# A change to a kernel

A Trainium2 kernel in raw Bass. Each change is traced through the code before it is run; then its result is given, and at the end why.

## The inputs

From the reference program:

~~~python
D_MODEL = 1024
BATCH = 1
SEQ = 512
DEPTH = 1
D_CONV = 1024
CONV_K = 31
D_RNN = 1280
LRU_HEADS = 16
LRU_BLOCK = D_RNN // LRU_HEADS
LRU_CONV_K = 4
LRU_C = 8.0
D_FF = ((int(math.ceil(8 * D_MODEL / 3)) + 255) // 256) * 256
IN_SPLITS = (2 * D_CONV, D_RNN, D_RNN, D_MODEL, D_MODEL)
D_IN = sum(IN_SPLITS)
EPS = 1e-6
D_FF_2 = 2816
N_MOD = 9
GLA_HEADS = 4
GLA_DK = D_MODEL // 2
GLA_DV = D_MODEL
GLA_HK = GLA_DK // GLA_HEADS
GLA_HV = GLA_DV // GLA_HEADS
GLA_RANK = 16
GLA_TAU = 16.0
GLA_CHUNK = 64
FOX_HEADS = 16
FOX_HD = D_MODEL // FOX_HEADS
FOX_W = FOX_HEADS * FOX_HD
Q_BLOCK = 128
SPLITS = (GLA_DK, GLA_DK, GLA_DV, GLA_RANK, GLA_DV, FOX_W, FOX_W, FOX_W, FOX_HEADS, D_MODEL, D_MODEL)
IN_COLS = 2 * GLA_DK + 2 * GLA_DV + GLA_RANK + 3 * FOX_W + FOX_HEADS + 2 * D_MODEL
_drawn_inputs = setup_inputs
def setup_inputs(seed=0):
    out = dict(first_inputs(seed))
    for name, value in second_inputs(seed + 1).items():
        if name != "x":
            out[name + "_2"] = value
    return out
def setup_inputs(seed=0):
    import zlib
    import numpy as np
    out = dict(_drawn_inputs(seed))
    spreads = {}
    factors = {'norm1_g': 4.742,
     'b_in': 2.683,
     'conv_dw_b': 10.443,
     'conv_ln_g': 28.54,
     'conv_ln_b': 29.64,
     'conv_b_out': 20.989,
     'lru_conv_b': 3.307,
     'lru_ba': 29.467,
     'lru_bx': 25.29,
     'norm2_g': 11.569,
     'norm_f_g': 2.668,
     'g_post_2': 3.064,
     'b_a_2': 4.912,
     'b_f_2': 52.408,
     'g_gla_2': 64.879,
     'w_pb_2': 4.3}
    for name, (base, spread) in spreads.items():
        noise = np.random.default_rng([zlib.crc32(name.encode()), seed]).standard_normal(out[name].shape)
        drawn = base * np.exp(spread * noise) if base else spread * noise
        out[name] = __import__('jax').numpy.asarray(drawn.astype(out[name].dtype))
    for name, factor in factors.items():
        out[name] = (out[name] * factor).astype(out[name].dtype)
    return out
~~~

## The kernel

This version passes the check below. Parts that the changes do not touch are left out, as marked.

~~~python
from contextlib import ExitStack
import concourse.bass as bass
from concourse import mybir
F32 = mybir.dt.float32
F32R = mybir.dt.float32r
I32 = mybir.dt.int32
U8 = mybir.dt.uint8
ACT = mybir.ActivationFunctionType
ALU = mybir.AluOpType
AX_X = mybir.AxisListType.X
ds = bass.ds
P = 128
T = 512
D = 1024
KD = D // P
D_RNN = 1280
KR = D_RNN // P
HEADS_LRU, LRU_BLOCK = 16, 80
TAPS, LTAPS = 31, 4
FF = 2816
FA, FB = 12, 10
PAD, LPAD = TAPS - 1, LTAPS - 1
EPS = 1e-6
GLA_HEADS, GLA_V = 4, 256
FOX_HEADS, FOX_HD = 16, 64
TAU = 16.0
# ... lines 27 to 33 left out
def make_plan():
# ... lines 35 to 41 left out
    for name, panels, tiles in order:
# ... lines 43 to 46 left out
    p, t, panels, tiles = plan["rv"]
# ... lines 48 to 56 left out
COLS = {}
# ... lines 58 to 64 left out
    NCOLS += _c
FILL_A = {n: 8 * i for i, n in enumerate(["h1", "u2", "hf1", "hf2", "hmix2", "ob", "hf3"])}
FILL_B = {}
_b = 0
for _n, _c in [("xb", 10), ("yb", 10), ("mix", 8), ("ffn1a", FA), ("ffn1b", FB), ("ffn2a", FA), ("ffn2b", FB), ("oa", 8),
# ... lines 70 to 76 stand in the diff
    GLA_IN += [f"k{_l}", f"q{_l}"] + (["d2"] if _l == 1 else []) + ([f"d{_l + 2}"] if _l < 6 else ["do"] if _l == 6 else [])
GLA_IN += [f"x{_n}" for _n in range(6)] + ["kd", "y"]
GLA_EXP = []
for _l in range(2, 8):
    GLA_EXP += [f"ef{_l}", f"es{_l}"]
GLA_EXP += ["eo", "ao"] + [f"sq{_n}" for _n in range(4)] + [f"on{_n}" for _n in range(4)]
GLA_MM = [f"m{_l}" for _l in range(8)] + ["o0", "o1", "pv0", "pv1"]
GLA_CP = ["ms"] + [f"c{_l}" for _l in range(8)] + ["ao"]
def build(nc, stream, ada, xT, cols_d, consts_d, masks_d, wa2_d, out, spill_ga, spill_gb, spill_rv):
    ctx = ExitStack()
    with ctx:
        def sb(name, shape, dt=F32):
            return ctx.enter_context(nc.sbuf_tensor(name, shape, dt))
        def sem(name):
            return ctx.enter_context(nc.semaphore(name))
# ... lines 92 to 98 left out
        U_ST, X_ST = PAD + T, LPAD + T
        XR0 = (KD + 1) * U_ST
        X0 = XR0 + (KR + 1) * X_ST
        S0 = X0 + KR * T
        G_END = S0 + 9 * T
        G = sb("G", [P, G_END])
        sq = sb("sq", [P, 2, T])
        tmp = sb("tmp", [P, 2, T])
        cols = sb("cols", [P, NCOLS])
        consts = sb("consts", [P, 2, P])
        ones = sb("ones", [P, P])
        masks = sb("masks", [P, 8, P], U8)
        small = sb("small", [P, 8, 16])
        mods = sb("mods", [P, 72])
        derived = sb("derived", [P, 7, 8])
# ... lines 114 to 119 left out
        def col(name, k):
            at, n = COLS[name]
            return cols[:, at + k:at + k + 1] if isinstance(k, int) else cols[:, ds(k + at, 1)]
        def tiles(at, n):
            return G[:, at:at + n * T].rearrange("p (n t) -> p n t", t=T)
        X = tiles(X0, KD)
        U = G[:, 0:XR0].rearrange("p (n t) -> p n t", t=U_ST)
        XR = G[:, XR0:X0].rearrange("p (n t) -> p n t", t=X_ST)
# ... lines 128 to 131 left out
        Y = tiles(0, KD)
        STG = [sq[:, 0, :], sq[:, 1, :]]
        ADA = G[:, 0:ADA_SLOTS * D].rearrange("p (n t) -> p n t", t=D)
        ADA_SUM = G[:, KD * T + 2 * D:KD * T + 3 * D]
        SIL = tiles(KD * T + 3 * D, 2)
        QK = tiles(0, 8)
        LA = tiles(8 * T, 4)
        QK_NEXT, LA_NEXT = tiles(0, 10), tiles(8 * T, 5)
        VA = G[:, 12 * T:20 * T].rearrange("p (n t) -> p n t", t=D)
        B0 = X0 + KD * T
        BC, KC, EE, EB, KQ, AD = (G[:, B0 + i * T:B0 + (i + 1) * T] for i in range(6))
        QX = G[:, B0 + 6 * T:B0 + 6 * T + 6 * P]
        AO = G[:, B0 + 6 * T + 6 * P:B0 + 6 * T + 12 * P]
        ON = G[:, B0 + 9 * T:B0 + 11 * T].rearrange("p (n t) -> p n t", t=GLA_V)
        LT = tiles(B0, 5)
        wa2 = G[0:16, B0 + 5 * T:B0 + 6 * T]
        RESET, LOW = sq[:, 0, :], sq[:, 1, :]
        E2 = [KC, EE]
        ONH = G[:, 0:8 * T].rearrange("p (h t e) -> p h t e", h=GLA_HEADS, e=GLA_V)
# ... lines 151 to 153 left out
        PR, PT = tiles(B0, 2), tiles(B0 + 2 * T, 2)
        FHL, FLO = b_lo[:, 9, :], b_lo[32:48, 10, :]
        GA2, GB2 = tiles(12 * T, KD), tiles(B0, KD)
        QH = [tiles(8 * T, 4)[:, 0:2, :], tiles(B0 + 4 * T, 4)[:, 0:2, :]]
        KH = [tiles(8 * T, 4)[:, 2:4, :], tiles(B0 + 4 * T, 4)[:, 2:4, :]]
        ROWS, FROWS = [slice(0, 64), slice(64, 128)], [slice(64, 96), slice(32, 64)]
        def gb2(m):
            return GB2[:, (m + 4) % 8, :]
# ... lines 162 to 169 stand in the diff
        ADA_ACC = pair[:, :]
        AUX, BCAST = bank[4], bank[5]
        A5 = [G[:, S0 + j * T:S0 + (j + 1) * T] for j in (6, 7, 8)] + [XR[:, KR, LPAD:X_ST], a5[:, :]]
        IG = [AUX[:, :], BCAST[:, :], G[:, S0 + 5 * T:S0 + 6 * T], sq[:, 0, :], sq[:, 1, :]]
        SQUARED, SCANNED = bank[6][:, :], bank[7][:, :]
        def conv_banks(m):
            return (AUX[:, :], BCAST[:, :]) if m in (1, 3) else (bank[6][:, :], bank[7][:, :])
# ... lines 177 to 182 left out
        a_val, a_hi_w, opa = sem("a_val"), sem("a_hi_w"), sem("opa")
# ... lines 184 to 186 left out
        ld_g2, ld_b2 = ([sem(f"ld_{n}2_{i}") for i in range(2)] for n in "gb")
        vchain = sem("vchain")
        achain = sem("achain")
        const_ready = sem("const_ready")
# ... lines 191 to 196 stand in the diff
        bc_ready = sem("bc_ready")
        x_ready = sem("x_ready")
        stage_out = [sem("stage_out0"), sem("stage_out1")]
        conv_done = sem("conv_done")
# ... lines 201 to 221 left out
            sem(f"fox_{n}") for n in ("nf", "s", "m", "p", "q", "t", "pt", "o"))
# ... lines 223 to 232 left out
            def next(self, ins):
                self.n += 1
                ins.then_inc(self.s, 1)
                self.eng.wait_ge(self.s, self.n if self.i is None else self.i * self.per + self.n)
# ... lines 237 to 257 left out
        def wait_evac(eng, name, i, j):
            t = tile_no(name, j)
            eng.wait_ge(evac[t % 4], i * per_turn(name)[1] + (t // 4 + 2))
# ... lines 261 to 266 left out
        def _(sp):
            def load(base, i, s, at=0):
                p = base + s
                sp.wait_ge(lo_done, i * 8 + (p + 1))
                src = stream[p + at] if isinstance(i, int) else stream[ds(i * 8 + (p + at), 1)].rearrange("a p c -> p (a c)")
# ... lines 272 to 300 left out
            for k in range(KD):
                sp.wait_ge(x_ready, X_FINAL + k + 1)
                sp.dma_start(out[:, k, :], X[:, k, :]).then_inc(out_done, 16)
            sp.wait_ge(out_done, 16 * KD)
        @block.gpsimd
        def _(pool):
# ... lines 307 to 310 left out
            def low_run(lo, hi):
                n = (hi - lo) // 8
                if n:
                    with pool.Fori(0, n) as i:
                        for s in range(8):
# ... lines 316 to 326 stand in the diff
                    pool.tensor_tensor(SQ_ACC, sq[:, 0, :], sq[:, 1, :], ALU.add).then_inc(sq_summed, 2)
                else:
                    pool.wait_ge(sq_summed, 8 * norm + k)
# ... lines 330 to 338 stand in the diff
                        low_run(at, to)
                        add_up(NORM[norm], k)
                        at = to
# ... lines 342 to 349 stand in the diff
                        low_run(at, to)
                        at = to
                        pool.wait_ge(conv_done, k + 1)
                        if k > 1:
                            pool.wait_ge(conv_added, k - 1)
                        pool.tensor_tensor(SQ_ACC, U[:, 0, PAD:U_ST] if k == 1 else SQ_ACC, U[:, k, PAD:U_ST], ALU.add)\
                            .then_inc(conv_added, 1)
            low_run(at, NPANELS)
        @block.scalar
        def _(act):
# ... lines 360 to 368 left out
            def tick(name, i, s, n=2):
                for x in range(s, s + n):
                    split(name, i, x + AHEAD)
            def square(norm, k, value):
# ... lines 373 to 380 stand in the diff
                        tick(name, 0, max(k - 4, 0), 1)
                    act.wait_ge(a_val, val + k + 1)
                    if shift is None:
                        act.activation(a_hi[:, k, :], tmp[:, k % 2, :], ACT.Copy).then_inc(a_hi_w, 1)
                    else:
                        act.activation(a_hi[:, k, :], tmp[:, k % 2, :], ACT.Identity, bias=shift(k)).then_inc(a_hi_w, 1)
            def packed_tick(name, m, K):
                lo, hi = -(-m * K // 4), -(-(m + 1) * K // 4)
# ... lines 389 to 396 left out
            def gates_turn(name, i, begun=0):
                for pr in range(2):
# ... lines 399 to 405 left out
                    act.activation(b_hi[:, ds(i * 2 + pr, 1), :].rearrange("p a t -> p (a t)"), tmp[:, pr, :],
                                   ACT.Copy).then_inc(b_hi_w, 1)
            def ffn_down(name, K, norm, copy):
                for m in range(KD):
                    packed_tick(name, m, K)
                    if copy:
                        wait_used(act, name, 0, ((m + 1) * K - 1) // 4)
                        act.activation(Y[:, m, :], bank_of(name, m)[:, :], ACT.Copy).then_inc(evac_of(name, m), 1)
# ... lines 414 to 419 stand in the diff
                ffn_gates(f"gu{n}b", FB // 2)
                ffn_down(f"dn{n}b", FB, norm, False)
            for j in range(4):
                act.dma_start(X[:, 2 * j:2 * j + 2, :], xT[:, 2 * j:2 * j + 2, :]).then_inc(ld_x[j], 16)
            act.dma_start(consts[:, :, :], consts_d).then_inc(ld_c, 16)
            act.dma_start(cols[:, :], cols_d).then_inc(ld_c, 16)
            act.dma_start(G[:, 0:8 * P], masks_d.rearrange("p a b -> p (a b)")).then_inc(ld_m, 16)
            act.wait_ge(const_ready, 1)
# ... lines 428 to 434 stand in the diff
            act.activation(small[:, 7, 0:8], cols[:, COLS["c_2"][0]:COLS["c_2"][0] + 8], ACT.Silu).then_inc(silc, 1)
            for s in range(AHEAD):
                split("win", 0, s)
            round_a("h1", 0, name="win")
            def begin_taps(m):
# ... lines 440 to 445 left out
                act.activation(odd, U[:, m + 1, 1:1 + T], ACT.Copy, scale=col("conv_dw_w", 8 + m)).then_inc(first_taps, 1)
            for i in range(4):
                for pr in range(2):
# ... lines 449 to 452 left out
                    wait_used(act, "win", i, 5 + 2 * pr)
                    wait_evac(act, "win", i, 2 * pr - 4)
# ... lines 455 to 547 left out
            for s in range(k_panels(KR, KD)):
                tick("lruo", 0, s, 1)
                if s == 1:
# ... lines 551 to 554 left out
                    act.dma_start(X[:, :, :], xT).then_inc(ld_x2, 16)
# ... lines 556 to 559 left out
                for k in {11: (0,), 12: (1,), 13: (2, 3), 14: (4,), 15: (5,), 16: (6, 7)}.get(s, ()):
                    act.wait_ge(a_val, 8 + k + 1)
                    act.activation(tmp[:, k % 2, :], tmp[:, k % 2, :], ACT.Silu, bias=col("conv_ln_b", k)).then_inc(u_silu, 1)
            for m in range(KD + 1):
                if m < KD:
                    tick("convo", 0, 2 * m)
                if m:
                    act.wait_ge(b_val, m)
                    act.activation(b_hi[:, m - 1, :], tmp[:, (m - 1) % 2, :], ACT.Copy).then_inc(b_hi_w, 1)
            for m in range(KD):
                tick("mix", 0, 2 * m)
                wait_evac(act, "mix", 0, m)
                square(NORM["n2"], m, X[:, m, :])
            round_a("hf1", 16, name="gu1a")
# ... lines 574 to 582 stand in the diff
                wait_used(act, "qka", t // 4, 4 + t % 4)
                act.activation(QK[:, t % 4 * 2 + t // 4, :], bank_of("qka", t)[:, :], ACT.Copy,
                               scale=float(P) ** -0.5 if t < 4 else 1.0).then_inc(evac_of("qka", t), 1)
            act.dma_start(wa2, wa2_d).then_inc(ld_w2, 16)
            tick("low", 0, 0)
            wait_used(act, "low", 0, 1)
            act.activation(LOW[0:16, :], AUX[0:16, :], ACT.Copy).then_inc(low_out, 1)
            act.activation(LOW[32:48, :], AUX[32:48, :], ACT.Identity, bias=cols[32:48, COLS["b_f_2"][0]:NCOLS])\
               .then_inc(low_out, 1)
            def softplus_step(func, scale, bias):
                for h in range(5):
                    rows = slice(0, P) if h < 4 else slice(32, 48)
                    src = LT[rows, h, :] if func != ACT.Abs else (LA[rows, h, :] if h < 4 else LOW[rows, :])
                    if func == ACT.Ln:
                        act.activation(LT[rows, h, :], src, func, scale=scale, bias=bias).then_inc(la_ln, 1)
# ... lines 598 to 630 left out
            with act.Fori(0, GLA_HEADS) as i:
# ... lines 632 to 644 left out
                for label in GLA_EXP:
                    kind, arg = label[:2], int(label[2:] or 0)
                    if kind in ("ef", "es"):
# ... lines 648 to 651 left out
                        ins = act.activation(v, v, ACT.Exp, scale=-1 / TAU if kind == "ef" else 1 / TAU)
                    elif kind == "eo":
                        keep_rows(4)
                        wait_in("do")
                        ins = act.activation(E2[0], E2[0], ACT.Exp, scale=1 / TAU)
# ... lines 657 to 688 left out
            def keep_qk(j):
                wait_used(act, "qkb", 0, 2 * j + 1)
                to = (KH if j % 2 else QH)[j // 2 % 2]
                for e in range(2):
                    ins = act.activation(to[ROWS[e], e, :], bank_of("qkb", j)[ROWS[e], :], ACT.Copy,
                                         scale=1.0 if j % 2 else FOX_HD ** -0.5)
# ... lines 695 to 758 left out
            for m in range(KD + 1):
# ... lines 760 to 766 left out
                if m:
                    act.wait_ge(b_val, 2 * KD + m)
                    act.activation(b_hi[:, m - 1, :], tmp[:, (m - 1) % 2, :], ACT.Copy).then_inc(b_hi_w, 1)
            for m in range(KD):
                tick("wout", 0, 2 * m)
                wait_used(act, "wout", 0, 2 * m + 1)
# ... lines 773 to 781 stand in the diff
        def _(pe):
            def panel(name, i, s, ks, out_ps, ops, first, last, q0=0, done=True, ready=None):
                p = PLAN[name][0] + s
                pe.wait_ge(lo_done, i * per_turn(name)[0] + (p + 1 + RING))
                hi, lo = ops
                for q, k in enumerate(ks):
# ... lines 788 to 793 left out
                    mm = pe.matmul(out_ps, w_hi, lo[:, k, :], start=False, stop=last and q == len(ks) - 1)
                if done:
                    mm.then_inc(used, 1)
# ... lines 797 to 800 left out
            def tile8(name, i, j, ops, ready, fill, wait_ops):
# ... lines 802 to 835 left out
            def tile_packed(name, m, K, ops, ready, fill, beside=None):
                bank_free(name, 0, m)
                k = 0
                while k < K:
                    f = m * K + k
                    n = min(4 - f % 4, K - k)
                    if m == 0:
                        pe.wait_ge(ready, fill + k + n)
# ... lines 844 to 848 left out
            def sum_tile(k, value, done):
                for tt in range(4):
                    mm = pe.matmul(AUX[:, tt:tt + 1], value[:, tt * P:(tt + 1) * P], ones[:, 0:1],
                                   start=(k == 0 and tt == 0), stop=(k == KD - 1 and tt == 3), skip_group_check=True)
                if done is not None:
                    mm.then_inc(done, 1)
            def sum_up(norm):
                pe.wait_ge(sq_summed, 8 * norm + KD - 1)
                sum_tile(0, SQ_ACC, None)
                sum_square(norm, KD - 1)
# ... lines 859 to 869 stand in the diff
                pe.wait_ge(sq_ready, 8 * NORM["nf"] + k + 1)
                for tt in range(4):
                    mm = pe.matmul(AUX[:, 2 * tt:2 * tt + 2], sq[:, k % 2, tt * P:(tt + 1) * P], one_g2[:, k, :],
                                   start=(k == 0 and tt == 0), stop=(k == KD - 1 and tt == 3), skip_group_check=True)
                mm.then_inc(sq_summed, 1)
            def keep_warm(n):
                for _ in range(n):
                    pe.matmul(bank[7][:, 0:P], ones[:, :], ones[:, :], start=True, stop=True)
            def broadcast(n, src=small[:, 1, 0:4], dst=BCAST, warm=0):
                keep_warm(warm)
                pe.wait_ge(st_ready, n)
                for j in range(4):
                    mm = pe.matmul(dst[:, j * P:(j + 1) * P], src[:, j:j + 1].to_broadcast([P, P]), ident,
                                   start=j == 0, stop=j == 3, skip_group_check=True)
                mm.then_inc(bc_ready, 1)
            def ffn(n, norm, ada_mods, fill):
                for half, K in (("a", FA), ("b", FB)):
# ... lines 887 to 889 left out
                    if with_ada:
                        m0 = 0 if half == "a" else 6
                        def ada_sum(turns_done):
                            pe.wait_ge(ada_used, turns_done * 8 + (8 * m0 + ADA_SLOTS))
                            for j in range(8):
                                mm = pe.matmul(AUX[:, 8 + j:9 + j], ADA_SUM[:, j * P:(j + 1) * P], ones[:, 0:1],
                                               start=(j == 0), stop=(j == 7), skip_group_check=True)
                            mm.then_inc(ada_psum, 1)
# ... lines 898 to 904 left out
                    if turns > with_ada:
                        first = 0 if half == "a" and not with_ada else 1
                        if not first:
                            first_turn(name, OPA, opa, fill)
                        with pe.Fori(max(with_ada, 1 - first), turns) as i:
                            wide_turn(name, i, OPA, opa, fill)
                    name = f"dn{n}{half}"
                    for m in range(KD):
                        tile_packed(name, m, K, OPB, opb, FILL_B[f"ffn{n}{half}"])
                        if n == 1 and half == "b" and m:
# ... lines 915 to 925 stand in the diff
            def lru_gates(half):
                name = f"gates{half}"
                for o in range(10):
                    m = o // 2
# ... lines 930 to 958 left out
            for m in range(KD):
                tile8("mix", 0, m, OPB, opb, FILL_B["mix"], m == 0)
            sum_up(NORM["n2"])
            broadcast(4, warm=8)
            keep_warm(10)
            ffn(1, NORM["nf"], True, FILL_A["hf1"])
            broadcast(5, src=small[:, 5, 0:4], warm=18)
# ... lines 966 to 976 stand in the diff
                pe.wait_ge(lo_done, i * per_turn(name)[0] + (p + 1 + RING))
                for j in range(4):
                    if k == 0:
                        bank_free(name, i, j)
# ... lines 981 to 985 left out
                    mm = pe.matmul(out_ps, lo[:, k, c], w_hi, start=False, stop=k == KD - 1)
                mm.then_inc(used, 1)
            fill = FILL_A["hmix2"]
# ... lines 989 to 1000 left out
            with pe.Fori(0, GLA_HEADS) as i:
# ... lines 1002 to 1016 left out
                for c in range(4):
                    cc = slice(c * P, (c + 1) * P)
                    mm = pe.matmul(bank[6][:, cc], KC[:, cc], q_h[:, cc], start=True, stop=True)
                mm.then_inc(gla_mm, 1)
                for l in range(1, 8):
# ... lines 1022 to 1024 left out
                    for c in range(4):
                        cc = slice(c * P, (c + 1) * P)
                        mm = pe.matmul(bank[6 + l % 2][:, cc], KQ[:, cc], KQ[:, cc], start=True, stop=True)
# ... lines 1028 to 1043 left out
                for t in range(4):
                    out_ps = bank[4 + t // 2][:, t % 2 * GLA_V:(t % 2 + 1) * GLA_V]
                    for j in range(t + 1):
                        a = AD[:, t * P:(t + 1) * P] if j == t else AO[:, place[j, t] * P:(place[j, t] + 1) * P]
                        mm = pe.matmul(out_ps, a, VA[:, j, ds(i * GLA_V, GLA_V)], start=j == 0, stop=j == t)
# ... lines 1049 to 1077 left out
            for m in range(KD):
# ... lines 1079 to 1082 left out
                for t in range(4):
                    mm = pe.transpose(bank[4 + m % 2][:, t * P:(t + 1) * P],
# ... lines 1085 to 1092 left out
            def turned(u):
# ... lines 1094 to 1097 left out
                for j in range(u // 2 % 4 + 1):
                    c = slice(j * P, (j + 1) * P)
                    mm = pe.transpose(bank[4 + u % 2][:, c], PR[:, u % 2, c], ident)
                mm.then_inc(fox_t, 1)
            for s in range(STEPS):
# ... lines 1103 to 1118 left out
                for j in range(t + 1):
                    for e in range(2):
                        mm = pe.matmul(bank_of("heads", p)[e * FOX_HD:(e + 1) * FOX_HD, t * P:(t + 1) * P],
                                       VB[:, j, (2 * p + e) * FOX_HD:(2 * p + e + 1) * FOX_HD],
                                       PT[:, e, j * P:(j + 1) * P], start=j == 0, stop=j == t, skip_group_check=True)
                mm.then_inc(fox_o, 1)
# ... lines 1125 to 1136 stand in the diff
        def _(dve):
            own = Steps(dve, vchain)
            stat = [0]
            filled = {"a": 0, "b": 0}
            def settle():
# ... lines 1142 to 1148 stand in the diff
                own.next(dve.tensor_tensor(a, y, y, ALU.mult))
                own.next(dve.scalar_tensor_tensor(out=b, in0=a, scalar=-0.703952253, in1=v, op0=ALU.mult, op1=ALU.mult))
                own.next(dve.scalar_tensor_tensor(out=y, in0=b, scalar=1.68191391, in1=y, op0=ALU.add, op1=ALU.mult))
# ... lines 1152 to 1158 stand in the diff
                    ins.then_inc(out, 1)
            RSQRT_STEPS = 9
            def norm_stat(norm):
                dve.wait_ge(sq_summed, 8 * (norm + 1))
                rsqrt(AUX[:, 0:4], 4, 1.0 / D, st_ready)
                stat[0] += 1
                dve.wait_ge(bc_ready, stat[0])
            def lo_a(fill, k, shift=None):
                dve.wait_ge(a_hi_w, FILL_A[fill] + k + 1)
                if shift is None:
                    ins = dve.tensor_tensor(a_lo[:, k, :], tmp[:, k % 2, :], a_hi[:, k, :].bitcast(F32), ALU.subtract)
                else:
                    ins = dve.scalar_tensor_tensor(out=a_lo[:, k, :], in0=tmp[:, k % 2, :], scalar=shift(k),
                                                   in1=a_hi[:, k, :].bitcast(F32), op0=ALU.add, op1=ALU.subtract)
                ins.then_inc(opa, 1)
            def operand_a(fill, scale, shift=None):
                for k in range(KD + 1):
                    if k < KD:
                        if k > 1:
                            dve.wait_ge(opa, FILL_A[fill] + k - 1)
                        dve.scalar_tensor_tensor(out=tmp[:, k % 2, :], in0=X[:, k, :], scalar=scale(k), in1=BCAST[:, :],
                                                 op0=ALU.mult, op1=ALU.mult).then_inc(a_val, 1)
                    if k:
                        lo_a(fill, k - 1, shift)
                filled["a"] = FILL_A[fill] + KD
            def ada_block(i, mod0, s):
# ... lines 1185 to 1187 left out
                if s == 0:
                    ins = dve.tensor_scalar(ADA_ACC, ADA[:, slot, :], c, None, ALU.mult)
                else:
                    ins = dve.scalar_tensor_tensor(out=ADA_SUM if s == 7 else ADA_ACC, in0=ADA[:, slot, :], scalar=c,
                                                   in1=ADA_ACC, op0=ALU.mult, op1=ALU.add)
                ins.then_inc(ada_used, 1)
                dve.wait_ge(ada_used, i * 8 + (8 * mod0 + s + 1 + ADA_SLOTS))
            def gate_pair(name, i, pr, at):
                wait_evac(dve, name, i, 2 * pr)
                wait_used(dve, name, i, 5 + 2 * pr)
                dve.wait_ge(opb, i * 2 + (at + pr - 1))
                dve.tensor_tensor(tmp[:, pr, :], SIL[:, pr, :], bank_of(name, 2 * pr + 1)[:, :], ALU.mult)\
                   .then_inc(evac_of(name, 2 * pr + 1), 1)
                dve.wait_ge(b_hi_w, i * 2 + (at + pr + 1))
# ... lines 1202 to 1204 left out
            def derive():
                for b in range(3):
                    own.next(dve.scalar_tensor_tensor(
                        out=derived[:, b, :], in0=mods[:, 24 * b + 8:24 * b + 16], scalar=1.0,
                        in1=cols[:, COLS["g_pre_2"][0] + 8 * b:COLS["g_pre_2"][0] + 8 * b + 8], op0=ALU.add, op1=ALU.mult))
                    own.next(dve.scalar_tensor_tensor(
                        out=derived[:, 3 + b, :], in0=mods[:, 24 * b + 16:24 * b + 24], scalar=1.0 if b == 1 else 0.5,
# ... lines 1212 to 1217 stand in the diff
                    turns = K // 2
                    ada_turns = 0 if not with_ada else (6 if half == "a" else 3)
                    at = FILL_B[f"ffn{n}{half}"]
                    mod0 = 0 if half == "a" else 6
# ... lines 1222 to 1249 left out
                    for m in range(KD):
                        if n > 1 and half == "a":
                            break
                        acc = X if n == 1 else Y
                        if n > 1:
                            wait_evac(dve, f"dn{n}a", 0, m)
# ... lines 1256 to 1261 stand in the diff
            for s, n in ((lo_done, RING), (used, SRING), (ada_used, ADA_SLOTS)):
                dve.memset(small[:, 4, 0:1], 0.0).then_inc(s, n)
                dve.wait_ge(s, n)
            assert PLAN["qkb"][1] % 4 == 0
            for s in evac:
                dve.memset(small[:, 4, 0:1], 0.0).then_inc(s, 1)
                dve.wait_ge(s, 1)
            dve.memset(small[:, 5, 0:1], 0.0).then_inc(const_ready, 1)
# ... lines 1270 to 1272 left out
            for j in range(4):
                dve.wait_ge(sq_ready, 2 * j + 2)
                dve.tensor_tensor(SQ_FIRST[:, 2 * j, :], SQ_FIRST[:, 2 * j, :], SQ_FIRST[:, 2 * j + 1, :], ALU.add).then_inc(pair_ready, 1)
# ... lines 1276 to 1301 left out
            def conv_taps(m, lo, hi):
                dst = U[:, m, PAD:U_ST]
                even, odd = conv_banks(m)
                for k in range(lo, hi):
# ... lines 1306 to 1309 left out
                    src, wk = U[:, m + 1, k:k + T], col("conv_dw_w", 8 * k + m)
                    acc = odd if k % 2 else even
                    if k == 0:
                        ins = dve.tensor_scalar(acc, src, wk, col("conv_dw_b", m), ALU.mult, ALU.add)
                    elif k == 1:
                        ins = dve.tensor_scalar(acc, src, wk, None, ALU.mult)
                    else:
                        ins = dve.scalar_tensor_tensor(out=tmp[:, 0, :] if k == TAPS - 2 else acc, in0=src, scalar=wk,
# ... lines 1318 to 1336 left out
            def lru_conv(m):
                wait_evac(dve, "win", 0, 16 + m)
                dst, acc = XR[:, m, LPAD:X_ST], bank[4 + m % 2][:, :]
# ... lines 1340 to 1424 left out
            for m in range(KD + 1):
                if m < KD:
# ... lines 1427 to 1429 left out
                    dve.scalar_tensor_tensor(out=tmp[:, m % 2, :], in0=bank_of("convo", m)[:, :], scalar=col("conv_b_out", m),
                                             in1=GA[:, m, :], op0=ALU.add, op1=ALU.mult).then_inc(evac_of("convo", m), 1)
                    wait_evac(dve, "convo", 0, m)
                    wait_evac(dve, "lruo", 0, m)
                    dve.tensor_tensor(tmp[:, m % 2, :], tmp[:, m % 2, :], GB[:, m, :], ALU.add).then_inc(b_val, 1)
                if m:
                    dve.wait_ge(b_hi_w, FILL_B["mix"] + m)
# ... lines 1437 to 1440 left out
            for m in range(KD):
                wait_used(dve, "mix", 0, 2 * m + 1)
                dve.tensor_tensor(X[:, m, :], X[:, m, :], bank_of("mix", m)[:, :], ALU.add)\
                   .then_inc(evac_of("mix", m), 1)
            norm_stat(NORM["n2"])
            operand_a("hf1", lambda k: col("norm2_g", k))
            ffn(1, True)
            dve.wait_ge(sq_summed, 8 * (NORM["nf"] + 1))
            sums = AUX[:, 0:8].rearrange("p (j w) -> p j w", w=2)
            r1, sum2, r12 = (small[:, r, 0:4] for r in (4, 6, 5))
            rsqrt(sums[:, :, 0], 4, 1.0 / D)
# ... lines 1452 to 1457 stand in the diff
            dve.wait_ge(bc_ready, stat[0] - 1)
            operand_a("hf2", lambda k: derived[:, 6, k:k + 1], lambda k: mods[:, k:k + 1])
            dve.wait_ge(bc_ready, stat[0])
            for k in range(KD):
                dve.scalar_tensor_tensor(out=X[:, k, :], in0=X[:, k, :], scalar=col("norm_f_g", k), in1=bank[6][:, :],
                                         op0=ALU.mult, op1=ALU.mult).then_inc(x_ready, 1)
            dve.wait_ge(x_ready, KD)
            def residual(b):
                for k in range(KD + 1):
                    if k < KD:
                        ins = dve.scalar_tensor_tensor(out=Y[:, k, :], in0=Y[:, k, :], scalar=derived[:, 3 + b, k:k + 1],
                                                       in1=BCAST[:, :], op0=ALU.mult, op1=ALU.mult)
                        if k:
                            own.behind(ins)
                        else:
                            own.n += 1
                            ins.then_inc(vchain, 1)
                    else:
# ... lines 1476 to 1488 stand in the diff
                dve.memset(small[:, 4, 0:1], 0.0).then_inc(s, n)
                dve.wait_ge(s, n)
            for s, n in ((gla_exp, 1), (gla_mm, 1), (rows_out[0], 16), (rows_out[1], 16)):
                dve.memset(small[:, 4, 0:1], 0.0).then_inc(s, n)
# ... lines 1493 to 1505 left out
            for e in range(2):
                at = FROWS[e].start
# ... lines 1508 to 1684 left out
            for m in range(KD + 1):
                if m < KD:
# ... lines 1687 to 1691 left out
                    dve.tensor_tensor(tmp[:, m % 2, :], bank_of("pb", m)[:, :], gb2(m), ALU.mult)\
                       .then_inc(evac_of("pb", m), 1)
                    wait_evac(dve, "pb", 0, m)
                    dve.tensor_tensor(tmp[:, m % 2, :], tmp[:, m % 2, :], GA2[:, m, :], ALU.add).then_inc(b_val, 1)
                if m:
                    dve.wait_ge(b_hi_w, FILL_B["merged"] + m)
# ... lines 1698 to 1707 stand in the diff
def lay_panels(w):
    import numpy as np
    K, N = w.shape
    t = w.reshape(K // P, P, N // P, P).transpose(2, 0, 1, 3).reshape(-1, P, P)
# ... lines 1712 to 1714 left out
def lay_rows(w):
    K, N = w.shape
# ... lines 1717 to 1720 left out
def alternate(a, b):
    import numpy as np
    K, N = a.shape
# ... lines 1724 to 1741 left out
def kernel(**inputs):
# ... lines 1743 to 1759 left out
    at = np.cumsum([0, 512, 512, 1024, 16, 1024, 1024, 1024, 1024, 16, 1024, 1024])
# ... lines 1761 to 1806 left out
~~~

## The check

Each version is built for the chip and then run in the instruction-level simulator with its race detector on. The run must end, and the outputs must be finite and agree with the reference within bounds. A version can fail by a data race, a semaphore race, a deadlock, NaN or inf, wrong values, a read of memory that it has not written, or a refusal by the build. The simulator fills memory that was never written with NaN and refuses most reads of bytes that still belong to an earlier tile.

## Change 1, to the kernel above

~~~diff
--- before.py
+++ after.py
@@ -70,7 +70,7 @@
                ("merged", 8), ("ffn3a", FA), ("ffn3b", FB)]:
     FILL_B[_n] = _b
     _b += _c
-NORM = {n: i for i, n in enumerate(["n1", "ln", "n2", "nf", "post1", "pre2", "post2", "pre3", "post3"])}
+NORM = {n: i for i, n in enumerate(["n1", "ln", "n2", "nf", "post1", "post2", "post3"])}
 GLA_FIRST, GLA_EXP_FIRST = ["bc", "kc", "d1"], ["eb", "ef1", "es1"]
 GLA_IN = []
 for _l in range(1, 8):
@@ -162,8 +162,10 @@
         def pa_out(m):
             return tiles(B0 + 8 * T, 3)[:, m, :] if m < 3 else tiles(8 * T, 4)[:, m - 3, :] if m < 7 else sq[:, 0, :]
         assert B0 + 11 * T <= G_END and 20 * T <= X0
-        SQ8, PAIRS, SQ_FIRST = tiles(8 * T, KD), tiles(16 * T, 4), tiles(S0, KD)
+        SQ_FIRST = tiles(S0, KD)
         SQ_ACC = tmp[:, 1, :]
+        CA, BA, CROSS, GSQ = G[:, 8 * T:9 * T], G[:, 9 * T:10 * T], tiles(10 * T, 2), tiles(12 * T, 2)
+        X_SUM, ROOT1, ROOT2, SUM_T = small[:, 5, 8:12], small[:, 4, 8:12], small[:, 4, 12:16], small[:, 6, 8:12]
         bank = [ctx.enter_context(nc.psum_tensor(f"bank{i}", [P, T], F32)) for i in range(6)]
         pair = ctx.enter_context(nc.psum_tensor("bank6", [P, 2 * T], F32))
         bank += [pair[:, 0:T], pair[:, T:2 * T]]
@@ -191,6 +193,7 @@
         sq_ready = sem("sq_ready")
         sq_summed = sem("sq_summed")
         pair_ready = sem("pair_ready")
+        gsq_ready, gsq_added, cross_ready, between = (sem(n) for n in ("gsq_ready", "gsq_added", "cross_ready", "between"))
         conv_added = sem("conv_added")
         mean_summed = sem("mean_summed")
         st_ready = sem("st_ready")
@@ -316,11 +319,6 @@
                             low(i, lo + s)
                 for s in range(lo + 8 * n, hi):
                     low(0, s)
-            def add_pairs(norm):
-                for j in range(4):
-                    pool.wait_ge(sq_ready, 8 * norm + 2 * j + 2)
-                    pool.tensor_tensor(PAIRS[:, j, :], SQ8[:, 2 * j, :], SQ8[:, 2 * j + 1, :], ALU.add)\
-                        .then_inc(pair_ready, 1)
             def add_up(norm, k):
                 pool.wait_ge(sq_ready, 8 * norm + k + 1)
                 if k == 1:
@@ -330,9 +328,8 @@
                     pool.tensor_tensor(SQ_ACC, SQ_ACC, sq[:, k % 2, :], ALU.add).then_inc(sq_summed, 1)
             pool.wait_ge(const_ready, 1)
             at = 0
-            for norm, stage, K in (("n1", "win", 0), ("n2", "mix", KD), ("post1", "dn2b", FB), ("pre2", "qka", 0),
-                                   ("post2", "wout", KD),
-                                   ("pre3", "gu3a", 0), ("post3", "dn3b", FB)):
+            for norm, stage, K in (("n1", "win", 0), ("n2", "mix", KD), ("post1", "dn2b", FB), ("post2", "wout", KD),
+                                   ("post3", "dn3b", FB)):
                 if K:
                     for k in range(1, KD - 1):
                         to = min(PLAN[stage][0] + ((k + 1) * K - 1) // 4 + 1 + AHEAD, NPANELS)
@@ -342,8 +339,6 @@
                 else:
                     to = PLAN[stage][0] + (AHEAD if at else 0)
                     low_run(at, to)
-                    if norm != "n1":
-                        add_pairs(NORM[norm])
                     at = to
                 if stage == "win":
                     for k, to in zip(range(1, KD - 1), (32, 42, 52, 62, PLAN["ga"][0] + 6, PLAN["gb"][0] - 5)):
@@ -373,8 +368,13 @@
                 if 8 * norm + k - 1 > 0:
                     act.wait_ge(sq_summed, 8 * norm + k - 1)
                 act.activation(sq[:, k % 2, :], value, ACT.Square).then_inc(sq_ready, 1)
-            def pair_square(k, value, where=SQ8):
-                act.activation(where[:, k, :], value, ACT.Square).then_inc(sq_ready, 1)
+            def first_square(k, value):
+                act.activation(SQ_FIRST[:, k, :], value, ACT.Square).then_inc(sq_ready, 1)
+            def weighted_square(b, m):
+                if m > 1:
+                    act.wait_ge(gsq_added, 6 * b + max(m - 2, 1))
+                act.activation(GSQ[:, m % 2, :], Y[:, m, :], ACT.Square, scale=derived[:, 3 + b, m:m + 1])\
+                   .then_inc(gsq_ready, 1)
             def round_a(fill, val, shift=None, name=None):
                 for k in range(KD):
                     if k in (0, 5, 6, 7):
@@ -414,6 +414,8 @@
                     if norm is not None:
                         wait_evac(act, name, 0, m)
                         square(norm, m, (X if norm in (NORM["n2"], NORM["nf"]) else Y)[:, m, :])
+                    if norm == NORM["post1"]:
+                        weighted_square(0, m)
             def ffn(n, norm):
                 ffn_gates(f"gu{n}a", FA // 2, 4)
                 ffn_down(f"dn{n}a", FA, None, n > 1)
@@ -428,7 +430,7 @@
             for k in range(KD):
                 if k % 2 == 0:
                     act.wait_ge(ld_x[k // 2], 16)
-                pair_square(k, X[:, k, :], SQ_FIRST)
+                first_square(k, X[:, k, :])
             act.wait_ge(ld_c, 32)
             own.next(act.activation(lru_t[:, 0, :], cols[:, COLS["lru_lambda"][0]:COLS["lru_lambda"][0] + KR], ACT.Abs))
             act.activation(lru_t[:, 1, :], lru_t[:, 0, :], ACT.Exp, scale=-1.0).then_inc(lam_e, 1)
@@ -574,9 +576,6 @@
             ffn(1, NORM["nf"])
             round_a("hf2", 24, lambda k: mods[:, k:k + 1], "gu2a")
             ffn(2, NORM["post1"])
-            for k in range(KD):
-                act.wait_ge(x_ready, KD + k + 1)
-                pair_square(k, X[:, k, :])
             round_a("hmix2", 32, lambda k: mods[:, 24 + k:25 + k], "qka")
             for t in range(8):
                 wide_tick("qka", t // 4, t % 4, 4 if t == 0 else 0)
@@ -773,9 +772,7 @@
                 act.activation(Y[:, m, :], bank_of("wout", m)[:, :], ACT.Copy).then_inc(evac_of("wout", m), 1)
                 wait_evac(act, "wout", 0, m)
                 square(NORM["post2"], m, Y[:, m, :])
-            for k in range(KD):
-                act.wait_ge(x_ready, 2 * KD + k + 1)
-                pair_square(k, X[:, k, :])
+                weighted_square(1, m)
             round_a("hf3", 40, lambda k: mods[:, 48 + k:49 + k], "gu3a")
             ffn(3, NORM["post3"])
         @block.tensor
@@ -859,11 +856,34 @@
             def sum_square(norm, k):
                 pe.wait_ge(sq_ready, 8 * norm + k + 1)
                 sum_tile(k, sq[:, k % 2, :], sq_summed)
-            def sum_pairs(n, norm):
+            def sum_at(sums, at, value, first=False):
+                for tt in range(4):
+                    mm = pe.matmul(sums[:, at + tt:at + tt + 1], value[:, tt * P:(tt + 1) * P], ones[:, 0:1],
+                                   start=first and tt == 0, stop=tt == 3, skip_group_check=True)
+                return mm
+            def sums_between(b, norm):
+                pe.wait_ge(sq_summed, 8 * norm + KD - 1)
+                sum_at(AUX, 0, SQ_ACC, True)
+                pe.wait_ge(cross_ready, 3 * b + 2)
+                sum_at(bank[6], 0, BA, True)
+                sum_at(bank[6], 4, CA)
+                pe.wait_ge(sq_ready, 8 * norm + KD)
+                sum_at(AUX, 0, sq[:, (KD - 1) % 2, :]).then_inc(sq_summed, 1)
+                pe.wait_ge(cross_ready, 3 * b + 3)
+                sum_at(bank[6], 4, CROSS[:, (KD - 1) % 2, :])
+                pe.wait_ge(gsq_ready, KD * (b + 1))
+                sum_at(bank[6], 0, GSQ[:, (KD - 1) % 2, :]).then_inc(between, 1)
+            def two_roots(n):
+                keep_warm(12)
+                broadcast(n, src=ROOT1)
+                keep_warm(14)
+                broadcast(n + 1, src=ROOT2, dst=bank[6])
+                keep_warm(22)
+            def sum_pairs():
                 for j in range(4):
-                    pe.wait_ge(pair_ready, 4 * n + j + 1)
+                    pe.wait_ge(pair_ready, j + 1)
                     for tt in range(4):
-                        mm = pe.matmul(AUX[:, tt:tt + 1], (SQ_FIRST[:, 2 * j] if n == 0 else PAIRS[:, j])[:, tt * P:(tt + 1) * P], ones[:, 0:1],
+                        mm = pe.matmul(AUX[:, tt:tt + 1], SQ_FIRST[:, 2 * j, tt * P:(tt + 1) * P], ones[:, 0:1],
                                        start=(j == 0 and tt == 0), stop=(j == 3 and tt == 3), skip_group_check=True)
                     mm.then_inc(sq_summed, 2)
             def sum_both(k):
@@ -915,11 +935,13 @@
                             sum_both(m - 1)
                 if n == 1:
                     sum_both(KD - 1)
+                elif n == 2:
+                    sums_between(0, norm)
                 else:
                     sum_up(norm)
             pe.wait_ge(const_ready, 1)
             keep_warm(14)
-            sum_pairs(0, "n1")
+            sum_pairs()
             broadcast(1, warm=8)
             keep_warm(10)
             wide_stage("win", OPA, opa, FILL_A["h1"], 9)
@@ -966,11 +988,7 @@
             broadcast(6, src=small[:, 4, 0:4], dst=bank[6])
             keep_warm(6)
             ffn(2, NORM["post1"], False, FILL_A["hf2"])
-            broadcast(7, warm=8)
-            keep_warm(26)
-            sum_pairs(1, "pre2")
-            broadcast(8, warm=8)
-            keep_warm(10)
+            two_roots(7)
             def row_panel(name, i, k, ops):
                 hi, lo = ops
                 p = PLAN[name][0] + k
@@ -1125,12 +1143,8 @@
             stage8("pb", OPA, opa, FILL_A["ob"], 2)
             for m in range(KD):
                 tile8("wout", 0, m, OPB, opb, FILL_B["merged"], m == 0)
-            sum_up(NORM["post2"])
-            broadcast(9, warm=8)
-            keep_warm(26)
-            sum_pairs(2, "pre3")
-            broadcast(10, warm=8)
-            keep_warm(10)
+            sums_between(1, NORM["post2"])
+            two_roots(9)
             ffn(3, NORM["post3"], False, FILL_A["hf3"])
             broadcast(11)
         @block.vector
@@ -1142,7 +1156,7 @@
                 for s, n in ((opa, filled["a"]), (opb, filled["b"])):
                     if n:
                         dve.wait_ge(s, n)
-            def rsqrt(value, n, scale, out=None):
+            def rsqrt(value, n, scale, out=None, to=None):
                 v, y, a, b = (small[:, r, 0:n] for r in range(4))
                 own.next(dve.tensor_scalar(v, value, scale, EPS, ALU.mult, ALU.add))
                 own.next(dve.tensor_scalar(y.bitcast(I32), v.bitcast(I32), -0.5, float(0x5F1FFFF9), ALU.mult, ALU.add))
@@ -1152,7 +1166,8 @@
                 own.next(dve.tensor_tensor(a, y, y, ALU.mult))
                 own.next(dve.scalar_tensor_tensor(out=b, in0=a, scalar=0.612372436, in1=v, op0=ALU.mult, op1=ALU.mult))
                 own.next(dve.scalar_tensor_tensor(out=a, in0=b, scalar=-2.04124145, in1=b, op0=ALU.add, op1=ALU.mult))
-                ins = dve.scalar_tensor_tensor(out=y, in0=a, scalar=1.875, in1=y, op0=ALU.add, op1=ALU.mult)
+                ins = dve.scalar_tensor_tensor(out=y if to is None else to, in0=a, scalar=1.875, in1=y, op0=ALU.add,
+                                               op1=ALU.mult)
                 if out is None:
                     own.next(ins)
                 else:
@@ -1212,6 +1227,27 @@
                         in1=cols[:, COLS["g_post_2"][0] + 8 * b:COLS["g_post_2"][0] + 8 * b + 8], op0=ALU.mult, op1=ALU.mult))
                 own.next(dve.tensor_tensor(derived[:, 6, :], derived[:, 0, :],
                                            cols[:, COLS["norm_f_g"][0]:COLS["norm_f_g"][0] + KD], ALU.mult))
+            def cross(b, name, m):
+                wait_evac(dve, name, 0, m)
+                z = dve.scalar_tensor_tensor(out=CROSS[:, m % 2, :], in0=Y[:, m, :], scalar=derived[:, 3 + b, m:m + 1],
+                                             in1=X[:, m, :], op0=ALU.mult, op1=ALU.mult)
+                if m == KD - 1:
+                    z.then_inc(cross_ready, 1)
+                    return
+                own.next(z)
+                if m:
+                    last = m == KD - 2
+                    both = dve.tensor_tensor(CA, CROSS[:, 0, :] if m == 1 else CA, CROSS[:, m % 2, :], ALU.add)
+                    if last:
+                        both.then_inc(cross_ready, 1)
+                    else:
+                        own.next(both)
+                    dve.wait_ge(gsq_ready, KD * b + m + 1)
+                    dve.tensor_tensor(BA, GSQ[:, 0, :] if m == 1 else BA, GSQ[:, m % 2, :], ALU.add)\
+                       .then_inc(gsq_added, 1)
+                    dve.wait_ge(gsq_added, 6 * b + m)
+                    if last:
+                        dve.memset(small[:, 6, 12:13], 0.0).then_inc(cross_ready, 1)
             def ffn(n, with_ada):
                 for half, K in (("a", FA), ("b", FB)):
                     name = f"gu{n}{half}"
@@ -1256,6 +1292,8 @@
                         wait_used(dve, name, 0, ((m + 1) * K - 1) // 4)
                         dve.tensor_tensor(acc[:, m, :], acc[:, m, :], bank_of(name, m)[:, :], ALU.add)\
                            .then_inc(evac_of(name, m), 1)
+                        if n == 2:
+                            cross(0, name, m)
             dve.memset(ones[:, :], 1.0).then_inc(vchain, 1)
             own.n += 1
             dve.wait_ge(vchain, 1)
@@ -1452,6 +1490,7 @@
             own.next(dve.tensor_copy(r1, small[:, 1, 0:4]))
             own.next(dve.tensor_tensor(sum2, sums[:, :, 1], r1, ALU.mult))
             own.next(dve.tensor_tensor(sum2, sum2, r1, ALU.mult))
+            own.next(dve.tensor_copy(X_SUM, sum2))
             rsqrt(sum2, 4, 1.0 / D)
             dve.tensor_tensor(r12, r1, small[:, 1, 0:4], ALU.mult).then_inc(st_ready, 2)
             stat[0] += 2
@@ -1476,13 +1515,46 @@
                         own.all()
                     if k:
                         dve.tensor_tensor(X[:, k - 1, :], X[:, k - 1, :], Y[:, k - 1, :], ALU.add).then_inc(x_ready, 1)
-            def modulated(b, fill):
-                operand_a(fill, lambda k: derived[:, b, k:k + 1], lambda k: mods[:, 24 * b + k:24 * b + k + 1])
+            def roots(b, norm):
+                dve.wait_ge(sq_summed, 8 * (norm + 1))
+                rsqrt(AUX[:, 0:4], 4, 1.0 / D, st_ready, ROOT1)
+                stat[0] += 1
+                dve.wait_ge(st_ready, stat[0])
+                dve.wait_ge(between, b + 1)
+                own.next(dve.tensor_tensor(SUM_T, bank[6][:, 0:4], ROOT1, ALU.mult))
+                own.next(dve.scalar_tensor_tensor(out=SUM_T, in0=bank[6][:, 4:8], scalar=2.0, in1=SUM_T, op0=ALU.mult,
+                                                  op1=ALU.add))
+                own.next(dve.tensor_tensor(SUM_T, SUM_T, ROOT1, ALU.mult))
+                own.next(dve.tensor_tensor(X_SUM, X_SUM, SUM_T, ALU.add))
+                own.next(dve.tensor_scalar(X_SUM, X_SUM, 0.0, None, ALU.max))
+                rsqrt(X_SUM, 4, 1.0 / D, st_ready, ROOT2)
+                stat[0] += 1
+            def next_block(b, fill):
+                shift = lambda k: mods[:, 24 * (b + 1) + k:24 * (b + 1) + k + 1]
+                def scaled(k):
+                    own.next(dve.scalar_tensor_tensor(out=Y[:, k, :], in0=Y[:, k, :], scalar=derived[:, 3 + b, k:k + 1],
+                                                      in1=BCAST[:, :], op0=ALU.mult, op1=ALU.mult))
+                dve.wait_ge(bc_ready, stat[0] - 1)
+                scaled(0)
+                for k in range(KD + 1):
+                    if k < KD:
+                        dve.tensor_tensor(X[:, k, :], X[:, k, :], Y[:, k, :], ALU.add).then_inc(x_ready, 1)
+                        if k < KD - 1:
+                            scaled(k + 1)
+                    if k:
+                        lo_a(fill, k - 1, shift)
+                    if k < KD:
+                        dve.wait_ge(x_ready, KD * (b + 1) + k + 1)
+                        if k == 0:
+                            dve.wait_ge(bc_ready, stat[0])
+                        if k > 1:
+                            dve.wait_ge(opa, FILL_A[fill] + k - 1)
+                        dve.scalar_tensor_tensor(out=tmp[:, k % 2, :], in0=X[:, k, :], scalar=derived[:, b + 1, k:k + 1],
+                                                 in1=bank[6][:, :], op0=ALU.mult, op1=ALU.mult).then_inc(a_val, 1)
+                filled["a"] = FILL_A[fill] + KD
             ffn(2, False)
-            norm_stat(NORM["post1"])
-            residual(0)
-            norm_stat(NORM["pre2"])
-            modulated(1, "hmix2")
+            roots(0, NORM["post1"])
+            next_block(0, "hmix2")
             own.next(dve.memset(RESET, 1.0))
             own.next(dve.memset(RESET.rearrange("p (n m) -> p n m", m=P)[:, :, 0:1], 0.0))
             for s, n in ((gla_in, 1), (gla_cp, 1), (fox_t, 2), (fox_pt, 2), (fox_p, 2)):
@@ -1698,10 +1770,10 @@
                     dve.tensor_tensor(b_lo[:, m - 1, :], tmp[:, (m - 1) % 2, :], b_hi[:, m - 1, :].bitcast(F32),
                                       ALU.subtract).then_inc(opb, 1)
             filled["a"], filled["b"] = FILL_A["ob"] + KD, FILL_B["merged"] + KD
-            norm_stat(NORM["post2"])
-            residual(1)
-            norm_stat(NORM["pre3"])
-            modulated(2, "hf3")
+            for m in range(KD):
+                cross(1, "wout", m)
+            roots(1, NORM["post2"])
+            next_block(1, "hf3")
             ffn(3, False)
             norm_stat(NORM["post3"])
             residual(2)
~~~

### Trace

1. Hunks in order.
   - `NORM` loses pre2 and pre3, giving post1=4, post2=5, post3=6.
   - SQ8 and PAIRS go. CA, BA, CROSS and GSQ sit in G[8T:14T]; X_SUM, ROOT1, ROOT2 and SUM_T are small columns.
   - Four semaphores are new.
   - Pool loses `add_pairs` and two entries of its stage list.
   - ACT gains `weighted_square` and drops two `pair_square` loops with their x_ready waits.
   - PE gains `sum_at`, `sums_between` and `two_roots`; `sum_pairs` becomes n1 only.
   - DVE: `rsqrt` gains `to`, and `cross`, `roots`, `next_block` and the X_SUM copy are new.

2. Counts after renumbering. sq_ready gets 8 per norm, and the 16 increments of pre2 and pre3 are gone along with their indices. sq_summed for post1: Pool gives 2 at k=1 and 1 each for k=2..6, making 8*4+7=39. PE waits 39 and its last `sum_at(AUX...)` makes 40. `roots` waits 8*5=40. For post2 ACT `square(5,0)` waits 39 and PE waits 47, then makes 48. post3 starts from 48. pair_ready now ends at 4, and `sum_pairs` waits j+1 ≤ 4.

3. st_ready and bc_ready. Entering block 0, stat is 6. `roots` makes it 7 and waits st_ready 7, then 8. PE runs broadcast(7) and broadcast(8). `next_block` waits bc_ready 7, then 8. Block 1 uses 9 and 10, and post3 uses 11. All match.

4. x_ready. Eight come from the norm_f scaling. `next_block(0)` waits 9..16 and increments to 16; block 1 goes to 24. `residual(2)` supplies the last eight, as the old `residual` calls totalled, so X_FINAL keeps its meaning.

5. Does the memory collide in block 0? T=512, D=2T. Y is 0:8T and SIL is 14T:16T. ADA_SUM is 12T:14T, used only in ffn 1, whose sums DVE has consumed before deriving mods. CA 8T, BA 9T, CROSS 10T:12T, GSQ 12T:14T stay clear of Y and SIL. X starts at 10543, above 14T=7168.

6. Block 1. GA2 is 12T:20T and overlaps GSQ. ACT writes GSQ in the wout loop, after `act.wait_ge(b_val, 2 * KD + m)` up to m=8; that increment rides on the add that reads GA2[m]. pa_out(3..6) is 8T:12T and overlaps CA, BA and CROSS. Its readers are left out, but it belongs to the stage before pb's sums. DVE `cross(1, "wout", 0)` first waits for an ACT evacuation issued after all b_val waits.

7. GSQ double buffer. ACT m=2 waits gsq_added 6b+1; BA at m=1 read both slots. m=3 waits 6b+1, and slot 1 was read at m=1. m=4 waits 6b+2, the reader of slot 0 at m=2. m=7 waits 6b+5, the reader at m=5. DVE at m waits gsq_ready 8b+m+1; the total per block is 8, and six gsq_added. Slot 1 of m=7 goes to PE after `gsq_ready, KD * (b + 1)`.

8. CROSS and sums. m=0 writes slot 0 and waits. m=1 writes slot 1, CA = slot0+slot1, awaited. m=6: CA += slot 0, increment 1; BA is awaited through gsq_added; the memset increments again, making 3b+2. m=7 writes slot 1, last read at m=5 and awaited then, making 3b+3. Could PE pass 3b+2 before CA or BA landed? The Trainium skill's PSUM page calls the VectorE queue strict FIFO, the two increments sit on that one engine, and the memset follows the wait on BA. The third increment comes later still. The memset's column, small[:,6,12], is apart from SUM_T at 8:12.

9. Is there a wait cycle? DVE `cross(m)` needs ACT weighted(m), which needs evac m (already given before `cross`), sq_summed 8n+m-1 (Pool add_up(m-2), at m=2 add_up(1)) and gsq_added of m-2 (at m=2 of m=1). Pool's add_up(m-2) needs low panels up to ceil((m-1)K/4)+AHEAD, which ACT has split by tick m. Of evacuations PE needs only older ones; its panels also wait for Pool's low panels (`lo_done`). At m=7 DVE waits on nothing from ACT beyond evac. PE waits 3b+2, sq_ready, 3b+3, gsq_ready, all produced without PE. No cycle.

10. PSUM bits. `sum_at(bank[6], 0, BA, True)` clears the bank at tt=0 and writes columns 0..3. `sum_at(bank[6], 4, CA)` lands on clear bits and overwrites. CROSS and GSQ then add onto set bits. AUX is the same: SQ_ACC starts, sq[1] adds. The stop flag has no effect per the skill's PSUM page, and the group check is skipped. A second start inside bank 6 would have wiped BA, but none exists.

11. Bank collisions. DVE reads AUX after sq_summed 40 while PE writes bank 6: different banks. DVE reads bank[6][:,0:8] after `between`. PE writes bank 6 again only in broadcast(8), after st_ready 8, which follows those reads. keep_warm uses bank 7. DVE reads BCAST (bank 5) in `scaled`, while PE writes 6 and 7.

12. Sources of broadcasts. The second rsqrt overwrites small rows 0..3 while PE may read ROOT1; ROOT1 is row 4, 8:12, so there is no overlap. ROOT2 is row 4, 12:16. r1 is row 4, 0:4.

13. `next_block` trips. k=0: X[0]+=Y[0] after scaled(0) is awaited, scaled(1), x_ready 9, bc_ready 8, tmp[0]. k=1: lo_a(0) after a_hi_w, tmp[1]. tmp[1] was SQ_ACC, whose PE read precedes sq_summed 40. k=2: lo_a(1), opa wait FILL+1 covers lo_a(0), tmp[0]. k=7: no scaled; k=8: lo_a(7). ACT round_a sees a_val 33..40 as before. The scales derived[b+1] and shifts 24(b+1)+k equal the old `modulated(b+1)`.

14. Arithmetic. X_SUM = Σ(xg)²·r1², the square sum of the scaled X. New sum = X_SUM + r(2Σxys + rΣ(ys)²), exactly what SUM_T builds, with s = derived[3+b] on both sides. Square with scale gives (s·y)². Rounding stays at fp32 level.

15. Pool's low_run now goes straight from dn2b's end to wout; panel indices stay contiguous. Operands: one PSUM tensor per DVE op, ACT scale a [P,1] pointer, GpSimd none new. X_SUM must survive GLA and fox in small[:,5,8:12]; the lines that might use row 5 are left out. Printed uses touch columns 0:4 only.

16. Weighing: no fault is found on the printed lines. The riskiest new access is PE reading CA and BA, closed by the gsq_added wait followed by the memset that raises cross_ready to 3b+2. What remains open is unseen use of small row 5 and of 8T:12T around pb. The forecast is a pass.

Verdict before the run: it passes the check (chance of passing: 84 in 100).

### Result

The version passed the check.

## Why change 1 passed

A near version failed with a data race:

~~~text
PsumBankConflict: PSUM bank conflict (core 0): DVE READ(bank4) and the earlier PE WRITE(bank4) both use PSUM bank 4, partitions 0-31, and nothing orders them: the earlier instruction is PE instruction #5486 and engine DVE is only synchronized with PE instructions through #5478.
Prior Instruction I-9218 :  PE Matmult out=[dt.float32@bank4_set+19:[[512, 128], [1, 1]]] in=[dt.float32@ones_set:[[128, 128], [1, 1]], dt.float32@G_set+7040:[[20271, 128], [1, 128]]] start_tensor_calc=False stop_tensor_calc=True tile_size=(128, 128) tile_position=(0, 0)  update:S[between]++1
[cut]
~~~

From that version to this one:

~~~diff
--- before.py
+++ after.py
@@ -857,21 +857,21 @@
                 pe.wait_ge(sq_ready, 8 * norm + k + 1)
                 sum_tile(k, sq[:, k % 2, :], sq_summed)
-            def sum_at(at, value, first=False):
+            def sum_at(sums, at, value, first=False):
                 for tt in range(4):
-                    mm = pe.matmul(AUX[:, at + tt:at + tt + 1], value[:, tt * P:(tt + 1) * P], ones[:, 0:1],
+                    mm = pe.matmul(sums[:, at + tt:at + tt + 1], value[:, tt * P:(tt + 1) * P], ones[:, 0:1],
                                    start=first and tt == 0, stop=tt == 3, skip_group_check=True)
                 return mm
             def sums_between(b, norm):
                 pe.wait_ge(sq_summed, 8 * norm + KD - 1)
-                sum_at(0, SQ_ACC, True)
+                sum_at(AUX, 0, SQ_ACC, True)
                 pe.wait_ge(cross_ready, 3 * b + 2)
-                sum_at(16, BA)
-                sum_at(20, CA)
+                sum_at(bank[6], 0, BA, True)
+                sum_at(bank[6], 4, CA)
                 pe.wait_ge(sq_ready, 8 * norm + KD)
-                sum_at(0, sq[:, (KD - 1) % 2, :]).then_inc(sq_summed, 1)
+                sum_at(AUX, 0, sq[:, (KD - 1) % 2, :]).then_inc(sq_summed, 1)
                 pe.wait_ge(cross_ready, 3 * b + 3)
-                sum_at(20, CROSS[:, (KD - 1) % 2, :])
+                sum_at(bank[6], 4, CROSS[:, (KD - 1) % 2, :])
                 pe.wait_ge(gsq_ready, KD * (b + 1))
-                sum_at(16, GSQ[:, (KD - 1) % 2, :]).then_inc(between, 1)
+                sum_at(bank[6], 0, GSQ[:, (KD - 1) % 2, :]).then_inc(between, 1)
             def two_roots(n):
                 keep_warm(12)
@@ -1522,6 +1522,6 @@
                 dve.wait_ge(st_ready, stat[0])
                 dve.wait_ge(between, b + 1)
-                own.next(dve.tensor_tensor(SUM_T, AUX[:, 16:20], ROOT1, ALU.mult))
-                own.next(dve.scalar_tensor_tensor(out=SUM_T, in0=AUX[:, 20:24], scalar=2.0, in1=SUM_T, op0=ALU.mult,
+                own.next(dve.tensor_tensor(SUM_T, bank[6][:, 0:4], ROOT1, ALU.mult))
+                own.next(dve.scalar_tensor_tensor(out=SUM_T, in0=bank[6][:, 4:8], scalar=2.0, in1=SUM_T, op0=ALU.mult,
                                                   op1=ALU.add))
                 own.next(dve.tensor_tensor(SUM_T, SUM_T, ROOT1, ALU.mult))
~~~

The easiest break is the bank that holds the between-norm sums. DVE reads `AUX[:, 0:4]` in `rsqrt` after `dve.wait_ge(sq_summed, 8 * (norm + 1))`, while PE is still issuing the CROSS and GSQ sums, which are released only by `between`. In this version those go to `bank[6]`: `sum_at(bank[6], 4, CROSS[:, (KD - 1) % 2, :])` and `sum_at(bank[6], 0, GSQ[:, (KD - 1) % 2, :]).then_inc(between, 1)`. DVE first reads `bank[6][:, 0:4]` after `dve.wait_ge(between, b + 1)`.

In the near version all four went to AUX, which is bank 4. The message names a PE matmul at bank4+19, a GSQ column of `sum_at(16, ...)`, carrying `update:S[between]++1`, against a DVE read of bank 4; DVE was synchronized only through PE #5478, the writer is #5486. The read is likely the one in `rsqrt(AUX[:, 0:4], ...)`, since the message cuts the DVE side.

The deciding rule, from the PSUM page and the message: two engines on one bank and quadrant must be ordered, even at disjoint columns. The page measures such a pair on trn2 as `PSUM_COLLISION`. The near version on a chip: not run.

`bank[6]` takes one `True` start per block, so its two column groups do not clear each other's bits.

The trace in hindsight. The forecast was right. Step 11 decided it: "DVE reads AUX after sq_summed 40 while PE writes bank 6: different banks", the very point on which the near version fails. Step 10 holds too: one start in bank 6, the CA sum on clear bits.

Step 8 holds: the increments are the add into CA at m=6, the memset, and CROSS at m=7, so 3b+2 is reached by the memset and the third comes later.

Step 6 rested on left-out lines for the readers of `pa_out`, and step 15 for other uses of small row 5. The pass settles both doubts for the simulator's check only.

To carry over. When a change splits a reduction so that one engine reads early results while PE still adds later ones, check that the two sets lie in different PSUM banks (or quadrants), and that the first read of the second set comes after a wait that covers its last sum.
